# Two-layer trunk: attention, mLSTM, squared-ReLU feed-forward, final RMS norm

A Trainium2 kernel in Tile, and a series of changes to it. Each change is traced through the code, then its result is given.

The kernel runs two layers over 256 tokens: every weight slice is loaded into `raws`, split by ScalarE and VectorE into `his` and `los`, and multiplied with the split activations `X` or `Y` in three matmuls per block. Work is written as Python generators that yield instructions, `Need` flags and `Take` requests for buffers or PSUM banks. `main` walks `steps` in order, and each finished bank is handed to an `evac` task. The order in which the generators' instructions are issued is the order from which the framework derives its dependencies, so `mark` and `Need` have to put each writer before its readers. The last layer's `out_norm` adds the final products to `x`, sums squares into `mean`, weights `x` into `xw` (a view of `sg[1]`), scales by `rstd` and stores.

## The inputs

The reference program's inputs, by name, type and shape:

~~~text
x: float32 [1, 256, 1024]
positions: int32 [1, 256]
norm_mix_w: float32 [2, 1024]
w_in: float32 [2, 1024, 5640]
b_in: float32 [2, 5640]
conv_w: float32 [2, 4, 1024]
conv_b: float32 [2, 1024]
mlstm_norm_w: float32 [2, 512]
w_proj_att: float32 [2, 512, 1024]
w_proj_mlstm: float32 [2, 512, 1024]
w_out: float32 [2, 1024, 1024]
norm_mlp_w: float32 [2, 1024]
w_ff1: float32 [2, 1024, 4096]
w_ff2: float32 [2, 4096, 1024]
final_norm_w: float32 [1024]
~~~

## The kernel

This version passes the check below. Parts that the changes do not touch are left out, as marked.

~~~python
import math
from contextlib import ExitStack
import numpy as np
import concourse.bass as bass
import concourse.tile as tile
from concourse import mybir
from concourse._compat import with_exitstack
F32 = mybir.dt.float32
F32R = mybir.dt.float32r
I32 = mybir.dt.int32
AF = mybir.ActivationFunctionType
OP = mybir.AluOpType
P = 128
S, D, DEPTH, D_IN, D_FF = 256, 1024, 2, 5640, 4096
KT = D // P
AQ, AK, AV, MQ, MK, MV, MO, MI, MF, GA, GB = (
    0, 512, 1024, 1536, 2048, 2560, 3072, 3584, 3588, 3592, 4616)
EPS = 1e-6
BIG = 1.0e30
N_SPLIT, N_RAW, WARM = 5, 6, (7, 1)
C_TRI, C_MASK, C_B8, C_FREQ, C_END = 0, 128, 256, 640, 648
def shape_constants():
# ... lines 23 to 26 left out
    def log_count(d):
        n = ((d >= 0) & (d <= 128)).astype(int) + ((d >= 0) & (d % 4 == 0)) + ((d >= 0) & (d % 16 == 0))
        return np.where(n > 0, 8.0 * np.log(np.maximum(n, 1)), -BIG)
# ... lines 30 to 36 left out
def few_bits(x, n):
    m, e = math.frexp(x)
    return math.ldexp(round(m * 2.0 ** n), e - n)
def parts(x, n, count):
    out = []
    for _ in range(count - 1):
        out.append(few_bits(x, n))
        x -= out[-1]
    return out + [float(np.float32(x))]
class Op:
    __slots__ = ("engine", "call", "ins", "outs", "cost", "after", "seen", "ready", "sure")
    def __init__(self, engine, call, ins, outs, cost, after=0.0):
        self.engine, self.call, self.cost, self.after = engine, call, cost, after
        self.ins = [s for a in ins for s in Plan.spans(a)]
        self.outs = [s for a in outs for s in Plan.spans(a)]
        self.seen = self.ready = self.sure = None
class Group:
    def __init__(self, *ops):
        self.ops, self.engine, self.cost = ops, ops[0].engine, sum(o.cost for o in ops)
class Plan:
    HOP, NEAR = 0.18, 0.13
    LATER = 1.5
    def __init__(self):
        self.now = {"pe": 1.0, "act": 3.1, "vec": 0.8, "gps": 1.3, "sync": 2.0, "act dma": 0.7, "gps dma": 1.3}
        self.memory, self.version = {}, {}
# ... lines 62 to 75 left out
    def meet(a, b):
        return a[0] <= b[1] and b[0] <= a[1] and a[2] <= b[3] and b[2] <= a[3]
# ... lines 78 to 114 left out
    def free_at(self, ap):
        return max([max(c[0], c[2]) for c in self.memory.get(ap.tensor.name, {}).values()], default=0.0)
class Timed:
    FIXED = {"act": 0.093, "vec": 0.067, "gps": 0.31}
    EACH = {"act": 0.00083, "vec": 0.00104, "gps": 0.0022}
    POINTER = {"act": 0.093, "vec": 0.065, "gps": 0.06}
    def __init__(self, name, engine):
        self.name, self.engine = name, engine
# ... lines 123 to 148 left out
            def call():
                f(*args, **kw)
# ... lines 151 to 161 left out
    def __init__(self, plan, tiles):
        self.plan, self.tiles = plan, list(tiles)
    def take(self, n):
        self.tiles.sort(key=lambda t: self.plan.free_at(t[:]))
        out, self.tiles = self.tiles[:n], self.tiles[n:]
        return out
    def give(self, *tiles):
        self.tiles.extend(tiles)
class Need:
    def __init__(self, *flags):
        self.flags = flags
class Take:
    def __init__(self, pool, n=1, keep=0):
        self.pool, self.n, self.keep = pool, n, keep
class Any:
    def __init__(self, *ops):
        self.ops = ops
class Task:
    def __init__(self, gen, rank):
        self.gen, self.rank, self.item = gen, rank, None
class Scheduler:
    NEARLY = {"pe": 0.02, "act": 0.12, "vec": 0.12, "gps": 0.12}
    def __init__(self, plan):
        self.plan, self.tasks, self.done = plan, [], set()
    def add(self, gen, rank=3):
        self.tasks.append(Task(gen, rank))
    def mark(self, *flags):
        self.done.update(flags)
# ... lines 190 to 227 left out
def trunk(ctx: ExitStack, tc: tile.TileContext, x_in, positions, norm_mix_w, w_in, b_in, conv_w, conv_b,
          mlstm_norm_w, w_proj_att, w_proj_mlstm, w_out, norm_mlp_w, w_ff1, w_ff2, final_norm_w, eye, consts, out):
    nc = tc.nc
    one = ctx.enter_context(tc.tile_pool(name="one", bufs=1))
    wpool = ctx.enter_context(tc.tile_pool(name="w", bufs=1))
    pp = ctx.enter_context(tc.tile_pool(name="ps", bufs=1, space=bass.MemoryType.PSUM))
# ... lines 234 to 240 left out
    def pool(name, shape, n, where=one):
        return Pool(plan, [where.tile([P, *shape], F32, name=f"{name}{i}") for i in range(n)])
# ... lines 243 to 250 left out
    raws = [wpool.tile([P, 2, 520], F32, name=f"raw{i}") for i in range(N_RAW)]
    his = [wpool.tile([P, 2, 520], F32R, name=f"hi{i}") for i in range(N_SPLIT)]
    los = [wpool.tile([P, 2, 520], F32R, name=f"lo{i}") for i in range(N_SPLIT)]
    cst = one.tile([P, C_END], F32, name="cst")
    ident = one.tile([P, P], F32, name="ident")
    x = one.tile([P, 2, D], F32, name="x")
    slot = [[one.tile([P, KT, S], F32R, name=f"slot{i}{j}") for j in "hl"] for i in range(2)]
    zc = one.tile([P, 8, S + 4], F32, name="zc")
    qkf = zc.rearrange("p a b -> p (a b)")[:, :2048].rearrange("p (q k t) -> p q k t", q=2, k=4)
    rot = one.tile([P, 4, S], F32, name="rot")
    mqk = one.tile([P, 8, S], F32, name="mqk")
    mog = one.tile([P, 2, 520], F32, name="mog")
    mv = one.tile([P, 2, 4, P + 1], F32, name="mv")
    va = one.tile([P, 2, 512], F32, name="va")
    num = one.tile([P, 2, 4, P + 1], F32, name="num")
    sg = [one.tile([P, 8, S], F32, name=f"sg{i}") for i in range(2)]
    bias = one.tile([P, 1032], F32, name="bias")
    nw = one.tile([P, 512], F32, name="nw")
    rbc = one.tile([P, S], F32, name="rbc")
    small = one.tile([P, 256], F32, name="small")
    col = [one.tile([P, 92], F32, name=f"col{l}") for l in range(DEPTH)]
    bcomb = one.tile([P, 8], F32, name="bcomb")
    hbias = one.tile([P, 16], F32, name="hbias")
    cos_f = one.tile([P, S], F32, name="cos_f")
    sin_f = one.tile([P, S], F32, name="sin_f")
    ones = one.tile([P, P], F32, name="ones")
    mu = one.tile([4, 2, S], F32, name="mu")
    half = one.tile([P, 3], F32, name="half")
    used = [0]
    def cols(n):
        used[0] += n
        assert used[0] <= 256
        return small[:, used[0] - n:used[0]]
    ssq4, ms, rstd, r2, mean, wcol0 = cols(4), cols(2), cols(2), cols(2), cols(2), cols(8)
    gate_a, gate_b, gate_c, gate_d = (cols(8) for _ in range(4))
    b_t, c_t, c_g, em, dm, gg, sq, fac = (cols(8) for _ in range(8))
    def rows(w, k0, c0, n):
        return w.rearrange("(k p) c -> p k c", p=P)[:, k0:k0 + 2, c0:c0 + n]
    def bcast(v, n):
        return bass.AP(tensor=v.tensor, offset=v.offset, ap=[[0, P], [1, n]])
    def mm(o, l, r, start, stop):
        return pe.matmul(o, l, r, start=start, stop=stop, skip_group_check=True)
    def halves(b):
        return b.rearrange("p (a t) -> p a t", a=2)
    steps = []
    at = {"step": 0, "part": 0.0}
    STEP = 2.84
    def loads(first):
        for i in range(first, len(steps)):
            yield Need(("lo", i - N_RAW))
            yield load(i)
            mark(("raw", i))
    def load(i, j=slice(0, 2), c=slice(0, None)):
        src, n, _ = steps[i]
        c = slice(c.start, c.stop or n)
        return sync.dma_start(out=raws[i % N_RAW][:, j, c], in_=src[:, j, c])
    def slack(kind):
        def rank():
            due = now["pe"] + (at[kind] - at["step"] - at["part"]) * STEP
            return 0.5 if due - now["act" if kind == "hi" else "vec"] < 5.0 else 4
        return rank
    def high(i, j=slice(0, 2), c=slice(0, None)):
        c = slice(c.start, c.stop or steps[i][1])
        return act.activation(his[i % N_SPLIT][:, j, c], raws[i % N_RAW][:, j, c], AF.Copy)
    def low(i, j=slice(0, 2), c=slice(0, None)):
        c, b = slice(c.start, c.stop or steps[i][1]), i % N_SPLIT
        return vec.tensor_tensor(los[b][:, j, c], raws[i % N_RAW][:, j, c], his[b][:, j, c], op=OP.subtract)
    def highs(first):
        for i in range(first, len(steps)):
            at["hi"] = i
            yield Need(("raw", i), ("step", i - N_SPLIT))
            yield high(i)
            mark(("hi", i))
    def lows(first):
        for i in range(first, len(steps)):
            at["lo"] = i
            yield Need(("hi", i))
            yield low(i)
            mark(("lo", i))
    KEEP = 2
    def by_feature(w, c0, xs, pairs, first, last, st, evac, early=False, flags=None):
        xh, xl = xs
        for kp in pairs:
            def fn(i, hi, lo, kp=kp):
                if flags and flags(kp):
                    yield Need(*flags(kp))
                if kp == first:
                    st["b"] = yield Take(banks, 2, KEEP)
                if not early:
                    yield Need(("hi", i))
                order = [(b, kt, blk, n) for b in range(2) for kt in range(2) for blk in range(2) for n in range(3)]
                if kp == first:
                    order.sort(key=lambda o: o[1])
                if early:
                    order = [(b, kt, blk, n) for kt in range(2) for b, n in
                             ((0, 0), (0, 1), (1, 0), (1, 1), (0, 2), (1, 2)) for blk in range(2)]
                for j, (b, kt, blk, n) in enumerate(order):
                    at["part"] = j / len(order)
                    if early:
                        yield Need(("x", kt), ("lo" if n == 2 else "hi", i, kt, b))
                    elif n == 2:
                        yield Need(("lo", i))
                    k, c = 2 * kp + kt, (2 * b + blk) * P
                    o = st["b"][b][:, blk * S:(blk + 1) * S]
                    yield mm(o, (hi, hi, lo)[n][:, kt, c:c + P], (xh, xl, xh)[n][:, k, :],
                             kp == first and blk == 0 and kt == 0 and n == 0, kp == last and kt == 1 and n == 2)
                    if kp == last and kt == 1 and blk == 1 and n == 2:
                        add(evac(b, st["b"][b]), 1)
            steps.append((rows(w, 2 * kp, c0, 512), 512, fn))
    def token_products(xs, hi, lo, kp, t, o, cs, new, last):
        xh, xl = xs
        ts = slice(t * P, (t + 1) * P)
        for kt in range(2):
            k = 2 * kp + kt
            yield mm(o, xl[:, k, ts], hi[:, kt, cs], new and kt == 0, False)
            yield mm(o, xh[:, k, ts], hi[:, kt, cs], False, False)
            yield mm(o, xh[:, k, ts], lo[:, kt, cs], False, last and kt == 1)
    def by_token(w, c0, n, xs, pairs, evac, st=None, begin=True, end=True, k0=0, widths=None, flags=None):
        st = {} if st is None else st
        widths = widths or [n]
        for kp in pairs:
            def fn(i, hi, lo, kp=kp):
                first, last = begin and kp == pairs[0], end and kp == pairs[-1]
                if flags and flags(kp):
                    yield Need(*flags(kp))
                if first:
                    got = yield Take(banks, 2 * len(widths), KEEP)
                    st["b"] = [got[t * len(widths):(t + 1) * len(widths)] for t in range(2)]
                yield Need(("hi", i), ("lo", i))
                for t in range(2):
                    c = 0
                    for w_i, wd in enumerate(widths):
                        at["part"] = (t * len(widths) + w_i) / (2 * len(widths))
                        bk = st["b"][t][w_i]
                        yield from token_products(xs, hi, lo, kp, t, bk[:, :wd], slice(c, c + wd), first, last)
                        if last:
                            add(evac(t, w_i, bk), 1)
                        c += wd
            steps.append((rows(w, k0 + 2 * kp, c0, n), n, fn))
    def by_token_last(w, c0, xs, evac, st, k0):
        kept = []
        def first(i, hi, lo):
            kept.append((hi, lo))
            yield Need(("hi", i), ("lo", i))
            yield from token_products(xs, hi, lo, 0, 0, st["b"][0][0], slice(0, 512), False, False)
        def second(i, hi, lo):
# ... lines 397 to 401 left out
            for n, bk in enumerate((st["b"][1][0], extra[0])):
                cs = slice(256 * n, 256 * n + 256)
                for kp in range(2):
                    yield from token_products(xs, *kept[kp], kp, 1, bk[:, cs], cs, n == 1 and kp == 0, kp == 1)
                add(evac(1, n, bk), 1)
        for kp, fn in enumerate((first, second)):
            steps.append((rows(w, k0 + 2 * kp, c0, 512), 512, fn))
    def transpose_x(kp, xs, wcol, js=(0, 1)):
        b, = yield Take(banks)
# ... lines 411 to 413 left out
        def high_x(j, k):
            return act.activation(xs[0][:, k, :], b[:, j * S:(j + 1) * S], AF.Copy, scale=wcol[:, k:k + 1])
        def low_x(j, k):
            return vec.scalar_tensor_tensor(xs[1][:, k, :], b[:, j * S:(j + 1) * S], wcol[:, k:k + 1],
                                            xs[0][:, k, :].bitcast(F32), op0=OP.mult, op1=OP.subtract)
# ... lines 419 to 422 left out
    def square_x(c, t):
        junk, = yield Take(bigs)
        yield act.activation(junk[:], x[:, t, c * 512:(c + 1) * 512], AF.Square,
                             accum_out=ssq4[:, 2 * t + c:2 * t + c + 1])
        bigs.give(junk)
    def mean_square():
        s4 = ssq4.rearrange("p (t c) -> p t c", c=2)
        yield vec.tensor_tensor(ms, s4[:, :, 0], s4[:, :, 1], op=OP.add)
        yield vec.tensor_scalar(ms, ms, 1.0 / D, EPS, op0=OP.mult, op1=OP.add)
    def root():
        yield gps.tensor_tensor(rstd, ms, half[:, 0:2], op=OP.pow)
    def broadcast_r():
        b, = yield Take(banks)
        yield Group(*[pe.transpose(b[:, t * P:(t + 1) * P], rstd[:, t:t + 1].to_broadcast([P, P]), ident)
                      for t in range(2)])
        yield act.activation(rbc, b[:, :S], AF.Copy)
        banks.give(b)
    MAGIC = 1.5 * 2.0 ** 23
    TWO_PI = 2.0 * math.pi
    def rope_tables(pos_i):
        pos = one.tile([P, 2], F32, name="pos")
        yield gps.tensor_copy(pos, pos_i)
        t = [one.tile([P, 2, 8], F32, name=f"ang{i}") for i in range(5)]
        a, r, f, g, h = t
        for i in range(2):
            yield gps.tensor_scalar(a[:, i, :], cst[:, C_FREQ:C_FREQ + 8], pos[:, i:i + 1], None, op0=OP.mult)
        yield gps.memset(f, 0.0)
        for bits in (20, 9):
            unit = 2.0 ** bits
            turns = unit / TWO_PI
            turns -= round(turns)
            ph = parts(turns, 12, 3)
            yield gps.tensor_scalar(r, a, MAGIC * unit, MAGIC * unit, op0=OP.add, op1=OP.subtract)
            yield gps.tensor_tensor(a, a, r, op=OP.subtract)
            for p_ in ph:
                yield gps.tensor_scalar(h, r, p_ / unit, None, op0=OP.mult)
                yield gps.tensor_tensor(f, h, f, op=OP.add)
                yield gps.tensor_scalar(g, f, MAGIC, MAGIC, op0=OP.add, op1=OP.subtract)
                yield gps.tensor_tensor(f, f, g, op=OP.subtract)
        pi2 = parts(TWO_PI, 12, 3)
        def fold(v):
            yield gps.tensor_scalar(g, v, 1.0 / TWO_PI, MAGIC, op0=OP.mult, op1=OP.add)
            yield gps.tensor_scalar(g, g, MAGIC, None, op0=OP.subtract)
            for p_ in pi2:
                yield gps.tensor_scalar(h, g, -p_, None, op0=OP.mult)
                yield gps.tensor_tensor(v, h, v, op=OP.add)
        yield from fold(a)
        yield gps.tensor_scalar(h, f, TWO_PI, None, op0=OP.mult)
        yield gps.tensor_tensor(a, h, a, op=OP.add)
        yield gps.tensor_scalar(r, a, math.pi / 2, None, op0=OP.add)
        for v in (r, a):
            yield from fold(v)
            yield gps.tensor_scalar(v, v, 3.1415925, -3.1415925, op0=OP.min, op1=OP.max)
        yield Need(("step", 17))
        wide = sg[1].rearrange("p a b -> p (a b)")[:, 0:2 * S].rearrange("p (c t j d) -> p c t j d", c=2, t=2, j=2)
        yield gps.memset(wide[:, 0], 1.0)
        yield gps.memset(wide[:, 1], 0.0)
        for c, v in enumerate((r, a)):
            yield act.activation(v, v, AF.Sin)
        for c, v in enumerate((r, a)):
            for t in range(2):
                vj = v[:, t, None, :].to_broadcast([P, 2, 8])
                yield gps.tensor_scalar(wide[:, c, t, :, 0:8], vj, (1.0, -1.0)[c], None, op0=OP.mult)
                yield gps.tensor_copy(wide[:, c, t, :, 8:16], vj)
        b, = yield Take(banks)
        yield Group(*[pe.transpose(b[:, c * S + t * P:c * S + (t + 1) * P],
                                   wide[:, c, t].rearrange("p j d -> p (j d)"), ident)
                      for c in range(2) for t in range(2)])
        yield act.activation(cos_f, b[:, 0:S], AF.Copy)
        yield act.activation(sin_f, b[:, S:2 * S], AF.Copy)
        banks.give(b)
        mark("rope")
    pos_i = one.tile([P, 2], I32, name="pos_i")
    flat = sg[0].rearrange("p a b -> p (a b)")
    prm = [flat[0:92, l * P:(l + 1) * P] for l in range(DEPTH)]
    def rows128(v, n):
        return bass.AP(tensor=v.tensor, offset=v.offset, ap=[[P, n], [1, P]])
    def load_params(l):
        for a, b, v in ((0, 8, norm_mix_w[l]), (8, 16, norm_mlp_w[l]), (16, 48, conv_w[l]), (48, 56, conv_b[l]),
                        (56, 64, b_in[l, MQ:MV]), (64, 80, b_in[l, GA:D_IN]), (80, 84, b_in[l, AV:MQ]),
                        (84, 92, b_in[l, AQ:AV])):
            yield gps.dma_start(out=prm[l][a:b], in_=rows128(v, b - a))
        mark((l, "params"))
    B_MV, B_MO = 0, 512
    def load_bias(l, q):
        yield q.dma_start(out=bias[:, B_MV:B_MV + 1032], in_=bcast(b_in[l, MV:GA], 1032))
        yield q.dma_start(out=nw, in_=bcast(mlstm_norm_w[l], 512))
        mark((l, "bias"))
    def layer(l, X, Y):
        W = w_in[l]
# ... lines 513 to 516 left out
        def pads():
            yield Need((l, "columns"), (l, "bias"))
            csum = gate_a
            yield vec.tensor_tensor(csum, cw[:, 0:8], cw[:, 8:16], op=OP.add)
            yield vec.tensor_tensor(csum, csum, cw[:, 16:24], op=OP.add)
            yield vec.tensor_tensor(csum, csum, cw[:, 24:32], op=OP.add)
            yield vec.tensor_tensor(csum, csum, b_mqk, op=OP.mult)
            yield vec.tensor_tensor(bcomb, csum, cb, op=OP.add)
            yield vec.tensor_scalar(zc[:, :, 0:3], b_mqk[:, :, None].to_broadcast([P, 8, 3]), -1.0, None, op0=OP.mult)
            mark(tag("pads"))
            yield vec.tensor_scalar(hbias, b_g, 0.5, None, op0=OP.mult)
            yield vec.tensor_scalar(nw, nw, 0.5, None, op0=OP.mult)
            mark(tag("pads2"))
        def mqk_evac(base):
            def evac(b, bk):
                k0 = base + 2 * b
                yield Need((l - 1, "xr"), tag("pads"))
                yield vec.tensor_tensor(zc[:, k0:k0 + 2, 3:S + 3], halves(bk), rbc[:, None, :].to_broadcast([P, 2, S]),
                                        op=OP.mult)
                banks.give(bk)
                add(conv(k0), 2)
            return evac
        def conv(k0):
            for k in (k0, k0 + 1):
                yield act.activation(mqk[:, k, :], zc[:, k, 3:S + 3], AF.Identity, scale=cw[:, 24 + k:25 + k],
                                     bias=bcomb[:, k:k + 1])
                for j in range(3):
                    yield vec.scalar_tensor_tensor(mqk[:, k, :], zc[:, k, j:j + S], cw[:, 8 * j + k:8 * j + k + 1],
                                                   mqk[:, k, :], op0=OP.mult, op1=OP.add)
            mark(tag(f"conv{k0}"))
            th_, = yield Take(bigs)
            th = halves(th_)
            yield act.activation(th, mqk[:, k0:k0 + 2, :], AF.Tanh, scale=0.5)
            yield vec.scalar_tensor_tensor(mqk[:, k0:k0 + 2, :], th, 1.0, mqk[:, k0:k0 + 2, :], op0=OP.add, op1=OP.mult)
            bigs.give(th_)
            mark(tag(f"silu{k0}"))
        def mog_evac(t, w_i, bk):
            yield Need((l, "bias"), (l - 1, "xroot"))
            c = slice(260 * w_i, 260 * w_i + 260)
            yield vec.scalar_tensor_tensor(mog[:, t, c], bk[:, :260], rstd[:, t:t + 1],
                                           bias[:, B_MO + 260 * w_i:B_MO + 260 * w_i + 260], op0=OP.mult, op1=OP.add)
            banks.give(bk)
            mark(tag(f"mog{t}{w_i}"))
        def gates():
# ... lines 561 to 563 left out
            yield act.activation(v(gate_a), fg, AF.Abs)
            yield act.activation(gate_a, gate_a, AF.Exp, scale=-1.0)
            yield vec.tensor_scalar(v(gate_d), fg, 0.0, None, op0=OP.min)
            yield vec.tensor_scalar(gate_b, gate_a, 2.0, None, op0=OP.add)
# ... lines 568 to 576 left out
            yield Group(pe.matmul(b[:, 0:8], cst[:, C_TRI:C_TRI + P], gate_d, start=True, stop=True),
                        pe.matmul(b[:, 8:12], ones, gate_d[:, 0:4], start=True, stop=True),
                        pe.matmul(b[0:4, 12:13], gate_d[:, 0:4], ones[:, 0:1], start=True, stop=True))
            yield act.activation(b_t, b[:, 0:8], AF.Copy)
            yield vec.tensor_tensor(v(c_t), mog[:, :, 512:516], v(b_t), op=OP.subtract)
            yield vec.tensor_tensor(c_g[:, 0:4], b[:, 8:12], c_t[:, 0:4], op=OP.add)
# ... lines 583 to 585 left out
            yield Group(*[pe.transpose(b[0:4, t * P:(t + 1) * P], c_t[:, 4 * t:4 * t + 4], ident) for t in range(2)])
            yield act.activation(mu[:, 1, :], b[0:4, 0:S], AF.Copy)
            banks.give(b)
            yield vec.tensor_tensor_scan(mu[:, 0, 0:P], mu[:, 1, 0:P], mu[:, 1, 0:P], 0.0, op0=OP.max, op1=OP.max)
# ... lines 590 to 593 left out
            if l == 0:
                yield Need("rope")
            yield sync.dma_start(out=mu_1.rearrange("p (h t) -> p h t", h=4), in_=mu[:, 0, :])
            mark(tag("mu"))
            yield Need(tag("mv0"), tag("mv1"), tag("mog00"), tag("mog10"))
            yield gps.partition_broadcast(bias[:, B_MV:B_MV + 4 * S], mu_1, channels=P)
            mark(tag("gates"))
        def output_gate():
# ... lines 602 to 606 left out
            banks.give(b)
            yield act.activation(em, em, AF.Exp, scale=-1.0)
            mark(tag("em"))
            yield act.activation(mog[:, :, 0:512], mog[:, :, 0:512], AF.Tanh, scale=0.5)
            yield Need(tag("pads2"))
            for t in range(2):
                yield vec.scalar_tensor_tensor(mog[:, t, 0:512], mog[:, t, 0:512], 1.0, nw, op0=OP.add, op1=OP.mult)
            mark(tag("mog"))
        def mv_evac(t, w_i, bk):
            yield vec.scalar_tensor_tensor(mv[:, t, :, 0:P], bk.rearrange("p (h d) -> p h d", h=4), rstd[:, t:t + 1],
                                           bias[:, B_MV:B_MV + 512].rearrange("p (h d) -> p h d", h=4),
                                           op0=OP.mult, op1=OP.add)
            banks.give(bk)
            mark(tag(f"mv{t}"))
        scale_b = 0.25 / math.sqrt(P)
        def mlstm(n):
            yield Need(tag("gates"), *[tag(f"silu{k}") for k in (0, 2, 4, 6)])
            for h in (n, n + 2):
                (e,), (pt,) = (yield Take(es)), (yield Take(pts))
                m = bias[:, B_MV + h * S:B_MV + (h + 1) * S]
                yield vec.tensor_tensor(e[:, 0:3:2, :], cst[:, None, C_MASK:C_MASK + P].to_broadcast([P, 2, P]),
                                        halves(m), op=OP.subtract)
                yield act.activation(e[:, 1, :], m[:, P:S], AF.Exp, scale=-1.0, bias=c_g[:, h:h + 1])
                yield act.activation(e[:, 0, :], e[:, 0, :], AF.Exp, bias=c_t[:, h:h + 1])
                yield act.activation(e[:, 2, :], e[:, 2, :], AF.Exp, bias=c_t[:, 4 + h:5 + h])
# ... lines 632 to 677 left out
        def aqk_evac(q):
            def evac(b, bk):
                z_, = yield Take(bigs)
                z = halves(z_)
                yield vec.tensor_tensor(z, halves(bk), rbc[:, None, :].to_broadcast([P, 2, S]), op=OP.mult)
                banks.give(bk)
                yield Need(*[tag(f"conv{k}") for k in ((0, 2), (2, 4, 6))[q]])
                for j in range(2):
                    k = 2 * b + j
                    yield act.activation(qkf[:, q, k, :], z[:, j, :], AF.Identity, bias=b_aqk[:, 4 * q + k:4 * q + k + 1])
                bigs.give(z_)
                mark(tag(f"aqk{q}{b}"))
            return evac
        def rotate(q):
            yield Need("rope", tag(f"aqk{q}0"), tag(f"aqk{q}1"), *([tag("rope0")] if q else []))
            for j in (0, 64):
                for c, d in ((0, 8), (8, 0)):
                    yield sync.dma_start(out=rot[j + c:j + c + 8], in_=qkf[j + d:j + d + 8, q])
            wide = lambda v: v[:, None, :].to_broadcast([P, 4, S])
            yield vec.tensor_tensor(qkf[:, q], qkf[:, q], wide(cos_f), op=OP.mult)
            yield vec.tensor_tensor(rot, rot, wide(sin_f), op=OP.mult)
            yield vec.tensor_tensor(qkf[:, q], qkf[:, q], rot, op=OP.add)
            mark(tag(f"rope{q}"))
        def av_evac(t, w_i, bk):
            yield act.activation(va[:, t, :], bk[:], AF.Copy, scale=rstd[:, t:t + 1])
            banks.give(bk)
            mark(tag(f"va{t}"))
        def attention(n, count):
            yield Need(tag("rope0"), tag("rope1"))
            for p in range(n, 4, count):
# ... lines 708 to 713 left out
                for t, j, c in parts_:
                    yield vec.tensor_tensor_reduce(sn[:, j, c], bs[j][:, c], cst[:, C_B8 + c.start:C_B8 + c.stop], -0.125,
                                                   3.0e38, op0=OP.add, op1=OP.min, accum_out=mn[:, j, t:t + 1])
                banks.give(*bs)
                for t, j, c in parts_:
                    yield act.activation(sn[:, j, c], sn[:, j, c], AF.Exp, scale=-1.0, bias=mn[:, j, t:t + 1],
                                         accum_out=mn[:, j, 2 + t:3 + t])
                yield vec.reciprocal(mn[:, :, 2:4], mn[:, :, 2:4])
                for t, j, c in parts_:
                    yield vec.tensor_scalar(sn[:, j, c], sn[:, j, c], mn[:, j, 2 + t:3 + t], None, op0=OP.mult)
                pt, = yield Take(ptas)
                for j in range(2):
# ... lines 726 to 728 left out
                    s3 = b[:, 0:3 * P].rearrange("p (a t) -> p a t", a=3)
                    yield Any(act.activation(pt[:, j], s3, AF.Copy), vec.tensor_copy(pt[:, j], s3))
                    banks.give(b)
                sns.give(sn)
# ... lines 733 to 743 left out
        def g_evac(g, c):
            def evac(b, bk):
                z_, = yield Take(bigs)
                z = halves(z_)
                yield vec.tensor_tensor(z, halves(bk), rbc[:, None, :].to_broadcast([P, 2, S]), op=OP.mult)
                banks.give(bk)
                yield Need(tag("gates"), tag("pads2"), (0, "columns"), (1, "columns"))
                for j in range(2):
                    k = 4 * c + 2 * b + j
                    yield act.activation(sg[g][:, k, :], z[:, j, :], AF.Tanh, scale=0.5,
                                         bias=hbias[:, 8 * g + k:8 * g + k + 1])
                bigs.give(z_)
                mark(tag(f"g{g}{2 * c + b}"))
            return evac
        def pb_evac(c):
            def evac(b, bk):
                k = 4 * c + 2 * b
                yield Need(tag(f"g1{k // 2}"))
                s = sg[1][:, k:k + 2, :]
                yield vec.scalar_tensor_tensor(s, s, 1.0, halves(bk), op0=OP.add, op1=OP.mult)
                banks.give(bk)
                mark(tag(f"pb{k // 2}"))
            return evac
        def pa_evac(c):
            def evac(b, bk):
# ... lines 769 to 773 left out
                yield vec.tensor_tensor(s, s, sg[1][:, k:k + 2, :], op=OP.add)
                yield act.activation(X[0][:, k:k + 2, :], s, AF.Copy)
                yield vec.tensor_tensor(X[1][:, k:k + 2, :], s, X[0][:, k:k + 2, :], op=OP.subtract)
                mark(tag(f"mix{k // 2}"))
            return evac
        def out_evac(c):
            def evac(t, w_i, bk):
                xs = x[:, t, c * 512:(c + 1) * 512]
                yield vec.scalar_tensor_tensor(xs, bk[:], 0.5, xs, op0=OP.mult, op1=OP.add)
                banks.give(bk)
                mark(tag(f"out{c}{t}"))
            return evac
        def next_x(c, xs, wcol, name, after):
            yield Need(*[tag(f"{after}{c}{t}") for t in range(2)])
            for kp in (2 * c, 2 * c + 1):
                yield from transpose_x(kp, xs, wcol)
                mark(tag(f"{name}{kp}"))
        def next_r(name, after):
# ... lines 792 to 796 left out
            if name == "h":
                yield vec.reciprocal(r2, ms)
                mark(tag("hr"))
            else:
                yield from root()
                mark(tag("xroot"))
                yield from broadcast_r()
                mark(tag("xr"))
        hid = lambda f: tuple(s[:, 4 * (f % 2):4 * (f % 2) + 4, :] for s in X)
        def ff_evac(f):
            def evac(b, bk):
                a, = yield Take(bigs)
                yield act.activation(a[:], bk[:], AF.Relu)
                banks.give(bk)
                yield act.activation(a[:], a[:], AF.Square)
                hh, hl = (s[:, 2 * b:2 * b + 2, :] for s in hid(f))
                yield Any(vec.tensor_copy(hh, halves(a)), act.activation(hh, halves(a), AF.Copy))
                yield vec.tensor_tensor(hl, halves(a), hh, op=OP.subtract)
                bigs.give(a)
                mark(tag(f"f{f}{b}"))
            return evac
        def ff2_evac(c):
            def evac(t, w_i, bk):
                xs = x[:, t, c * 512:(c + 1) * 512]
                yield Need(tag("hr"))
                yield vec.scalar_tensor_tensor(xs, bk[:], r2[:, t:t + 1], xs, op0=OP.mult, op1=OP.add)
                banks.give(bk)
                mark(tag(f"ff{c}{t}"))
            return evac
        def out_norm(c):
            fw = sg[0].rearrange("p a b -> p (a b)")[:, 0:D]
            xw = sg[1].rearrange("p a b -> p (a b)").rearrange("p (t d) -> p t d", t=2)
            ov = out.rearrange("o (t p) d -> p (o t) d", p=P)
            def plus(t, bk, c0, c1):
                xs = x[:, t, c0:c1]
                yield Need(tag("hr"))
                yield vec.scalar_tensor_tensor(xs, bk[:, c0 - 512 * c:c1 - 512 * c], r2[:, t:t + 1], xs,
                                               op0=OP.mult, op1=OP.add)
                banks.give(bk)
            def total(t, n, c0, c1):
                junk, = yield Take(bigs)
                if n < 2:
                    m, s2 = mean[:, t:t + 1], ssq4[:, 2 * t + n:2 * t + n + 1]
                    yield act.activation(junk[:, 0:c1 - c0], x[:, t, c0:c1], AF.Square, accum_out=s2)
                    if n == 0:
                        yield vec.tensor_scalar(m, s2, 1.0 / D, EPS, op0=OP.mult, op1=OP.add)
                    else:
                        yield vec.scalar_tensor_tensor(m, s2, 1.0 / D, m, op0=OP.mult, op1=OP.add)
                    bigs.give(junk)
                    return
                yield vec.tensor_tensor_reduce(junk[:, 0:c1 - c0], x[:, t, c0:c1], x[:, t, c0:c1], 1.0 / D,
                                               mean[:, t:t + 1], op0=OP.mult, op1=OP.add,
                                               accum_out=mean[:, t:t + 1])
                bigs.give(junk)
            def weigh(t, c0, c1):
                yield vec.tensor_tensor(xw[:, t, c0:c1], x[:, t, c0:c1], fw[:, c0:c1], op=OP.mult)
            def evac(t, n, bk):
                c0 = 512 * c
                if c == 0 or t == 0:
                    yield from plus(t, bk, c0, c0 + 512)
                    yield from total(t, c, c0, c0 + 512)
                    if c == 1:
                        yield gps.tensor_tensor(rstd[:, 0:1], mean[:, 0:1], half[:, 0:1], op=OP.pow)
                        mark("r0")
                        add(store_first(), 2)
                    yield from weigh(t, c0, c0 + 512)
                    mark(tag(f"total{c}{t}"))
                elif n == 0:
                    yield Need(tag("total01"))
                    yield from plus(1, bk, 512, D)
                    mark("first")
                    yield from total(1, 1, 512, 768)
                    mark("first total")
                else:
                    yield Need("first", "r0")
                    yield from plus(1, bk, 768, D)
                    yield Need("first total")
                    yield from total(1, 2, 768, D)
                    yield gps.tensor_tensor(rstd[:, 1:2], mean[:, 1:2], half[:, 0:1], op=OP.pow)
                    yield from weigh(1, 512, D)
                    r = rstd[:, 1:2]
                    yield vec.tensor_scalar(xw[:, 1, 384:D], xw[:, 1, 384:D], r, None, op0=OP.mult)
                    yield act.activation(xw[:, 1, 0:384], xw[:, 1, 0:384], AF.Copy, scale=r)
                    yield sync.dma_start(out=ov[:, 1, 384:D], in_=xw[:, 1, 384:D])
                    yield act.dma_start(out=ov[:, 1, 0:384], in_=xw[:, 1, 0:384])
            def store_first():
                yield Need(tag("total10"))
                yield act.activation(xw[:, 0], xw[:, 0], AF.Copy, scale=rstd[:, 0:1])
                yield sync.dma_start(out=ov[:, 0], in_=xw[:, 0])
            return evac
        def begin():
            add(pads(), 1)
            add(gates(), 1.5)
            add(output_gate(), 3)
            for n in range(2):
                add(mlstm(n), 2.5)
            add(mlstm_out(), 2)
            for q in range(2):
                add(rotate(q), 2)
            for n in range(2):
                add(attention(n, 2), 2.5)
            for c in range(2):
                add(next_x(c, Y, w_mlp, "h", "out"), 1)
            add(next_r("h", "out"), 3)
            if l + 1 < DEPTH:
                for c in range(2):
                    add(next_x(c, Y, col[l + 1][:, 0:8], "x", "ff"), 1)
                add(next_r("x", "ff"), 1)
        def last_loads():
            yield Need(tag("yb1"), *[tag(f"mix{k}") for k in range(4)])
            if l + 1 < DEPTH:
                yield from load_bias(l + 1, gps)
            else:
                yield gps.dma_start(out=sg[0].rearrange("p a b -> p (a b)")[:, 0:D], in_=bcast(final_norm_w, D))
        starts.append((len(steps), begin))
        q, k = {}, {}
        for kp in range(4):
            by_feature(W, MQ, X, (kp,), 0, 3, q, mqk_evac(0), l == 0 and kp == 0, lambda kp: [(l - 1, f"x{kp}")])
            by_feature(W, MK, X, (kp,), 0, 3, k, mqk_evac(4), l == 0 and kp == 0)
        by_token(W, MO, 520, X, (0, 1, 2, 3), mog_evac, widths=[260, 260])
        by_token(W, MV, 512, X, (0, 1, 2, 3), mv_evac)
        for i, c0 in enumerate((AQ, AK)):
            by_feature(W, c0, X, (0, 1, 2, 3), 0, 3, {}, aqk_evac(i))
        by_token(W, AV, 512, X, (0, 1, 2, 3), av_evac)
        for g, c0 in ((1, GB), (0, GA)):
            for c in range(2):
                by_feature(W, c0 + 512 * c, X, (0, 1, 2, 3), 0, 3, {}, g_evac(g, c))
        yb = tuple(s[:, 4:8, :] for s in Y)
        ya = tuple(s[:, 0:4, :] for s in Y)
        for c in range(2):
            by_feature(w_proj_mlstm[l], 512 * c, yb, (0, 1), 0, 1, {}, pb_evac(c), flags=lambda kp: [tag(f"yb{kp}")])
        for c in range(2):
            by_feature(w_proj_att[l], 512 * c, ya, (0, 1), 0, 1, {}, pa_evac(c),
                       flags=lambda kp: [tag(f"ya{2 * kp}"), tag(f"ya{2 * kp + 1}")])
        for c in range(2):
            by_token(w_out[l], 512 * c, 512, X, (0, 1, 2, 3), out_evac(c), flags=lambda kp: [tag(f"mix{kp}")])
        starts.append((len(steps), lambda: add(last_loads(), 3)))
        f0, f1 = {}, {}
        for kp in range(4):
            by_feature(w_ff1[l], 0, Y, (kp,), 0, 3, f0, ff_evac(0), flags=lambda kp: [tag(f"h{kp}")])
            by_feature(w_ff1[l], 512, Y, (kp,), 0, 3, f1, ff_evac(1))
        acc = [{}, {}]
        for f in range(8):
            for c in range(2):
                evac = (ff2_evac if l + 1 < DEPTH else out_norm)(c)
                if l + 1 == DEPTH and f == 7 and c == 1:
                    by_token_last(w_ff2[l], 512 * c, hid(f), evac, acc[c], 4 * f)
                else:
                    by_token(w_ff2[l], 512 * c, 512, hid(f), (0, 1), evac, acc[c], begin=f == 0, end=f == 7, k0=4 * f,
                             flags=lambda kp, f=f: [tag(f"f{f}{kp}")])
            if f + 2 < 8:
                by_feature(w_ff1[l], 512 * (f + 2), Y, (0, 1, 2, 3), 0, 3, {}, ff_evac(f + 2))
    starts = []
    X, Y = slot
    for l in range(DEPTH):
        layer(l, X, Y)
        X, Y = Y, X
    xv = x_in.rearrange("o (t p) d -> p (o t) d", p=P)
    w0 = one.tile([8, P], F32, name="w0")
    X = slot[0]
    def warm(n):
        b, = yield Take(banks)
        for i in range(n):
            yield mm(b[:, 0:P], ones, ones, True, True)
        banks.give(b)
    def columns(l):
        yield Need((l, "params"), ("step", 3 + 5 * l))
        b, = yield Take(banks)
        yield pe.transpose(b[:, 0:92], prm[l], ident[0:92, 0:92])
        yield vec.tensor_copy(col[l], b[:, 0:92])
        banks.give(b)
        mark((l, "columns"))
# ... lines 969 to 971 left out
    def first_loads():
        def load_x(a, b):
            return sync.dma_start(out=x[:, :, a * P:b * P], in_=xv[:, :, a * P:b * P])
        def whole(i):
            yield load(i)
            mark(("raw", i))
# ... lines 978 to 987 left out
        for kp in range(1, 4):
# ... lines 989 to 991 left out
            for i in ((2, 3), (4,), (5,))[kp - 1]:
                yield from whole(i)
        yield sync.dma_start(out=cst, in_=consts)
        mark("cst")
        yield from load_bias(0, sync)
        add(loads(N_RAW), 0)
    def first_params():
        yield from load_params(0)
        yield gps.dma_start(out=pos_i, in_=positions.rearrange("o (t p) -> p (o t)", p=P))
        yield from load_params(1)
        yield gps.memset(mv[:, :, :, P:P + 1], 1.0)
        yield gps.memset(rot, 0.0)
        yield Need("cst")
        yield from rope_tables(pos_i)
    def first_constants():
        yield act.dma_start(out=ident, in_=eye)
        yield act.dma_start(out=w0, in_=rows128(norm_mix_w[0], 8))
        yield vec.memset(ones, 1.0)
        yield gps.memset(half[:, 0:2], -0.5)
        yield act.activation(mean, half[:, 0:2], AF.Exp)
    def first_split(n):
        i, j, c, flags = pieces[n]
# ... lines 1014 to 1018 left out
        if n + 1 == len(pieces):
            mark(("hi", 0), ("lo", 0), ("hi", 1), ("lo", 1))
            for i in (highs, lows):
                add(i(2), slack("hi" if i is highs else "lo"))
    def first_x():
        yield from first_constants()
# ... lines 1025 to 1050 left out
    def main():
        begins = dict(starts)
        for i, (src, n, fn) in enumerate(steps):
            if i in begins:
                begins[i]()
            at["step"], at["part"] = i, 0.0
            yield from fn(i, his[i % N_SPLIT], los[i % N_SPLIT])
            mark(("step", i))
    at["hi"] = at["lo"] = 0
    mark(*[(kind, -i) for kind in ("step", "lo") for i in range(1, 10)])
    add(first_loads(), 0)
    add(first_params(), 2)
# ... lines 1063 to 1070 left out
_INS = ["x", "positions", "norm_mix_w", "w_in", "b_in", "conv_w", "conv_b", "mlstm_norm_w", "w_proj_att",
        "w_proj_mlstm", "w_out", "norm_mlp_w", "w_ff1", "w_ff2", "final_norm_w"]
def kernel(**inputs):
# ... lines 1074 to 1077 left out
    for name in _INS:
        a = np.ascontiguousarray(inputs[name])
        arrays[f"in_{name}"] = a
        args.append(nc.dram_tensor(f"in_{name}", a.shape, mybir.dt.from_np(a.dtype), kind="ExternalInput").ap())
    arrays["in_eye"] = np.eye(P, dtype=np.float32)
    args.append(nc.dram_tensor("in_eye", (P, P), F32, kind="ExternalInput").ap())
    arrays["in_consts"] = shape_constants()
    args.append(nc.dram_tensor("in_consts", (P, C_END), F32, kind="ExternalInput").ap())
    args.append(nc.dram_tensor("out_0", (1, S, D), F32, kind="ExternalOutput").ap())
# ... lines 1087 to 1091 left out
~~~

## The check

Each version is built for the chip and then run in the instruction-level simulator with its race detector on. The run must end, and the outputs must be finite and agree with the reference within bounds. A version can fail by a data race (a PSUM bank conflict among them), a semaphore race, a deadlock, NaN or inf, wrong values, a read of memory that it has not written, or a refusal by the build. The simulator fills memory that was never written with NaN and refuses most reads of bytes that still belong to an earlier tile. Tile gives a tile its slot at its first write; tiles of one tag take their slots in the order in which the code first writes them, while other ready work may be reordered; a deadlock over slots is found when the kernel is built.

## Change 1, to the kernel above

~~~diff
--- before.py
+++ after.py
@@ -473,7 +473,6 @@
         for v in (r, a):
             yield from fold(v)
             yield gps.tensor_scalar(v, v, 3.1415925, -3.1415925, op0=OP.min, op1=OP.max)
-        yield Need(("step", 17))
         wide = sg[1].rearrange("p a b -> p (a b)")[:, 0:2 * S].rearrange("p (c t j d) -> p c t j d", c=2, t=2, j=2)
         yield gps.memset(wide[:, 0], 1.0)
         yield gps.memset(wide[:, 1], 0.0)
~~~

The change removes the wait on `("step", 17)` in `rope_tables`, so the fill of `wide` and the sine work after it may be issued earlier. Two things are to be checked: whether the part of `sg[1]` under `wide` holds no other live data until the transposes have read it, and whether the bank that `rope_tables` takes from `banks` leaves the early steps able to proceed.

`wide` covers 512 columns of the flattened `sg[1]`, its planes 0 and 1. In layer 0 the steps run 8 for `MQ` and `MK`, then 4 each for `MO`, `MV`, `AQ`, `AK` and `AV`, so the `GB` products start at step 28. Their `g_evac` writes `sg[1]` behind `Need(tag("gates"), ...)`. In layer 0 `gates` passes `yield Need("rope")` before it marks that flag, and `rope_tables` marks `"rope"` after both copies out of the transposes' bank. `pb_evac` waits for `g1`, and `xw` belongs to the last layer. This chain protects `wide` with no help from step 17. `rotate`, which reads `cos_f` and `sin_f`, also waits for `"rope"`.

Between `b, = yield Take(banks)` and `banks.give(b)` stand one `Group` of four transposes and two `act.activation` copies. There is no `Need` and no second `Take` in that stretch. The early products hold two banks for `q` and two for `k`, and return them in their own evacuations. The one bank here comes back whatever step `main` has reached, so a step that waits for it waits on work that needs no step, and no circle forms.

Verdict: it passes the check.

Result: the version passed the check.

## Change 2, to the kernel above

~~~diff
--- before.py
+++ after.py
@@ -867,13 +867,14 @@
                     mark("first")
                     yield from total(1, 1, 512, 768)
                     mark("first total")
+                    yield from weigh(1, 512, 768)
                 else:
                     yield Need("first", "r0")
                     yield from plus(1, bk, 768, D)
                     yield Need("first total")
                     yield from total(1, 2, 768, D)
                     yield gps.tensor_tensor(rstd[:, 1:2], mean[:, 1:2], half[:, 0:1], op=OP.pow)
-                    yield from weigh(1, 512, D)
+                    yield from weigh(1, 768, D)
                     r = rstd[:, 1:2]
                     yield vec.tensor_scalar(xw[:, 1, 384:D], xw[:, 1, 384:D], r, None, op0=OP.mult)
                     yield act.activation(xw[:, 1, 0:384], xw[:, 1, 0:384], AF.Copy, scale=r)
@@ -883,6 +884,8 @@
                 yield Need(tag("total10"))
                 yield act.activation(xw[:, 0], xw[:, 0], AF.Copy, scale=rstd[:, 0:1])
                 yield sync.dma_start(out=ov[:, 0], in_=xw[:, 0])
+            if c == 1:
+                add(store_first(), 2)
             return evac
         def begin():
             add(pads(), 1)
~~~

The change splits `weigh(1, 512, D)` between two evacuations and also adds a `store_first()` task in the body of `out_norm` when `c == 1`. Two things are to be checked: whether `weigh(1, 512, 768)` is issued before the `tensor_scalar` over `xw[:, 1, 384:D]`, and whether `xw[:, 0]` is scaled by `rstd[:, 0:1]` exactly once over all tasks added.

`total(1, 1, 512, 768)` issues its last instruction, and one resume then runs `mark("first total")` and yields `weigh(1, 512, 768)`. The other task still has a total, the power on `gps` and `weigh(1, 768, D)` ahead of its `tensor_scalar`, while this ready instruction has equal rank and was added first. The first place holds.

`evac = (ff2_evac if l + 1 < DEPTH else out_norm)(c)` stands inside `for f in range(8)` and `for c in range(2)`. In the last layer the body of `out_norm` therefore runs eight times with `c == 1`, and each run now adds a `store_first()` task. The `add(store_first(), 2)` after `mark("r0")` remains, which makes nine. All nine wait for `tag("total10")`, marked once, and then go on.

Each task executes `xw[:, 0] = xw[:, 0] * rstd[:, 0:1]` in place and then stores. Every task's scaling precedes its own store, so the last store issued reads data scaled nine times. A later scaling also has to wait for an earlier store's read of `xw[:, 0]`, so that last store's data stays. Tokens 0 to 127 leave with the ninth power of their factor: wrong values.

Verdict: it gives wrong values.

Result: the version gave wrong values.

~~~text
output 0 (1, 256, 1024): relative error 7.003e-01 (under 2e-2 is asked for); farthest at (0, 25, 196): -0.035606253892183304 for -4.487302303314209
~~~

## Change 3, to the kernel above

This one passes the check and is taken as given; later changes start from it.

~~~diff
--- before.py
+++ after.py
@@ -867,13 +867,14 @@
                     mark("first")
                     yield from total(1, 1, 512, 768)
                     mark("first total")
+                    yield from weigh(1, 512, 768)
                 else:
                     yield Need("first", "r0")
                     yield from plus(1, bk, 768, D)
                     yield Need("first total")
                     yield from total(1, 2, 768, D)
                     yield gps.tensor_tensor(rstd[:, 1:2], mean[:, 1:2], half[:, 0:1], op=OP.pow)
-                    yield from weigh(1, 512, D)
+                    yield from weigh(1, 768, D)
                     r = rstd[:, 1:2]
                     yield vec.tensor_scalar(xw[:, 1, 384:D], xw[:, 1, 384:D], r, None, op0=OP.mult)
                     yield act.activation(xw[:, 1, 0:384], xw[:, 1, 0:384], AF.Copy, scale=r)
~~~

## Change 4, on top of change 3

~~~diff
--- before.py
+++ after.py
@@ -473,7 +473,6 @@
         for v in (r, a):
             yield from fold(v)
             yield gps.tensor_scalar(v, v, 3.1415925, -3.1415925, op0=OP.min, op1=OP.max)
-        yield Need(("step", 17))
         wide = sg[1].rearrange("p a b -> p (a b)")[:, 0:2 * S].rearrange("p (c t j d) -> p c t j d", c=2, t=2, j=2)
         yield gps.memset(wide[:, 0], 1.0)
         yield gps.memset(wide[:, 1], 0.0)
~~~

The change removes `Need(("step", 17))` from `rope_tables`, letting the memsets of `wide`, the sines and the transposes be issued at an earlier point. Two things are to be checked: whether the early steps can still obtain the banks they need while `rope_tables` holds one, and whether no other task writes the `sg[1]` columns under `wide` between its memsets and its transposes.

`rope_tables` takes one bank, issues a `Group` of four transposes, copies the two halves into `cos_f` and `sin_f`, and calls `banks.give(b)`. Nothing between the `Take` and the `give` is a `Need` or another `Take`. Everything the transposes read from `wide` has been issued by the same generator before the `Take`. The early steps want two banks for `q` and two for `k`, taken in steps 0 and 1. A step that lacks just this bank waits for six instructions that depend on no step, so it goes on after the `give`.

The memsets, the sine products and the transposes of `wide` use planes 0 and 1 of `sg[1]`. The first other writer of those planes in layer 0 is the `sync.dma_start` into `mu_1` in `gates`, behind `Need("rope")`; after it comes `g_evac(1, 0)`, whose products begin at step 28 and whose `Tanh` waits for `tag("gates")`. `gates` waits for `"rope"` in layer 0 before it marks that flag, and `"rope"` is marked after both copies. The `weigh` calls of the version it starts from write `sg[1]` through `xw` only in the last layer. `wide` stays intact until it has been read.

Verdict: it passes the check.

Result: the version passed the check.
